# A change to a kernel

A Trainium2 kernel in raw Bass. Each change is traced through the code before it is run; then its result is given, and at the end why.

## The inputs

From the reference program:

~~~python
D_MODEL = 1024
BATCH = 1
SEQ = 512
DEPTH = 2
N_A_LAYERS = DEPTH // 2
N_B_LAYERS = DEPTH - N_A_LAYERS
D_SSM = D_MODEL
SSM_GROUP = 16
N_GROUPS = D_SSM // SSM_GROUP
STATE = 64
N_HEADS = 16
HEAD_DIM = 64
D_ATT = N_HEADS * HEAD_DIM
D_FF = 2816
CONV_W = 3
Q_BLOCK = 128
EPS = 1e-6
DT_MIN = 1e-3
DT_MAX = 1e-1
CTX_LEN = 256
GRID_W = 64
ROPE_BASE = 10000.0
GQA_HEADS = 8
GQA_KV_HEADS = 2
GQA_HEAD_DIM = 64
MLA_HEADS = 8
MLA_Q_RANK = 256
MLA_KV_RANK = 128
MLA_NOPE_DIM = 64
MLA_ROPE_DIM = 32
MLA_V_DIM = 64
ATTN_WIDTH = GQA_HEADS * GQA_HEAD_DIM + MLA_HEADS * MLA_V_DIM
ATTN_SPLITS = (GQA_HEADS * GQA_HEAD_DIM, GQA_KV_HEADS * GQA_HEAD_DIM, GQA_KV_HEADS * GQA_HEAD_DIM,
               MLA_Q_RANK, MLA_KV_RANK, MLA_ROPE_DIM, ATTN_WIDTH)
ATTN_IN = (GQA_HEADS + 2 * GQA_KV_HEADS) * GQA_HEAD_DIM + MLA_Q_RANK + MLA_KV_RANK + MLA_ROPE_DIM + ATTN_WIDTH
HY_WIDTH = D_MODEL
HY_ORDER = 2
HY_SHORT = 3
HY_BANDS = 16
HY_EMB = 1 + 2 * HY_BANDS
HY_FFN = 64
def setup_inputs(seed=0):
    out = dict(first_inputs(seed))
    for name, value in second_inputs(seed + 1).items():
        if name != "x":
            out[name + "_2"] = value
    return out
def setup_inputs(seed=0):
    import zlib
    import numpy as np
    out = dict(_drawn_inputs(seed))
    spreads = {}
    factors = {'norm_mix': 5.403,
     'norm_ffn': 2.794,
     'norm_kv': 5.363,
     'norm_final': 2.871,
     'ssm_a_re': 8.0,
     'ssm_b_re': 3.208,
     'ssm_b_im': 3.172,
     'ssm_c_re': 3.218,
     'ssm_c_im': 3.164,
     'ffn_conv_b': 8.0,
     'ctx_2': 3.129,
     'ada_b_2': 4.483,
     'norm_w_2': 4.952,
     'attn_q_norm_2': 8.0,
     'attn_k_norm_2': 8.0,
     'mla_q_norm_2': 8.0,
     'mla_kv_norm_2': 8.0,
     'hy_conv_b_2': 21.495,
     'hy_ffn_b1_2': 4.393,
     'hy_ffn_b2_2': 3.472,
     'hy_freq_2': 8.0}
    for name, (base, spread) in spreads.items():
        noise = np.random.default_rng([zlib.crc32(name.encode()), seed]).standard_normal(out[name].shape)
        drawn = base * np.exp(spread * noise) if base else spread * noise
        out[name] = __import__('jax').numpy.asarray(drawn.astype(out[name].dtype))
    for name, factor in factors.items():
        out[name] = (out[name] * factor).astype(out[name].dtype)
    return out
~~~

## The kernel

This version passes the check below. Parts that the changes do not touch are left out, as marked.

~~~python
from contextlib import ExitStack
import numpy as np
import concourse.bass as bass
from concourse import mybir
ALU = mybir.AluOpType
ACT = mybir.ActivationFunctionType
AX = mybir.AxisListType
F32 = mybir.dt.float32
F32R = mybir.dt.float32r
P = 128
D = 1024
KT = D // P
L = 512
LC = 256
LA = LC + L
F = 2816
FT = F // P
G, GS, ST = 64, 16, 64
GH = G // 2
CH = 8
NC_ = L // CH
# ... lines 22 to 24 left out
PANEL = 8 * 256
SLOTS = 4
HALF = KT * P
# ... lines 28 to 45 left out
MATS = {n: i for i, n in enumerate(("ident", "ones", "negtri", "negones", "blk", "rope", "later"))}
def build(nc, A, out):
    ctx = ExitStack()
    with ctx:
# ... lines 50 to 62 left out
        with nc.sbuf_tensor("Hb", [P, KT * L], F32) as Hb, nc.sbuf_tensor("ring", [P, SLOTS * PANEL], F32) as ring, \
                nc.sbuf_tensor("big", [P, BIG], F32) as big:
            pass
        with nc.sbuf_tensor("h_hi", [P, KT * L], F32R) as h_hi, nc.sbuf_tensor("raw", [P, 4 * HALF], F32) as raw, \
                nc.sbuf_tensor("h_lo", [P, KT * L], F32R) as h_lo, nc.sbuf_tensor("f_hi", [P, FT * L], F32R) as f_hi, \
                nc.sbuf_tensor("f_lo", [P, FT * L], F32R) as f_lo, nc.sbuf_tensor("w_hi", [P, 2 * HALF], F32R) as w_hi, \
                nc.sbuf_tensor("w_lo", [P, 2 * HALF], F32R) as w_lo, \
                nc.sbuf_tensor("ffn_buf", [P, BIG - 2 * FT * L - 4 * HALF], F32) as ffn_buf:
            pass
        with nc.sbuf_tensor("fore", [P, KT * L + SLOTS * PANEL + 26624], F32), \
                nc.sbuf_tensor("tail", [P, BIG - 26624], F32R) as tail:
            pass
        ctx.enter_context(nc.sbuf_tensor("rest", [P, KT * L + SLOTS * PANEL + BIG], F32))
# ... lines 76 to 78 left out
        def mat(n):
            return mats[:, MATS[n] * P:(MATS[n] + 1) * P]
        def col(n, i=0, r=P):
            return cols[0:r, COLS[n] + i:COLS[n] + i + 1]
        bank_full = [sem(f"bank_full{b}") for b in range(8)]
        bank_free = [sem(f"bank_free{b}") for b in range(8)]
        slot_full = [sem(f"slot_full{s}") for s in range(SLOTS)]
        raw_full = [sem(f"raw_full{s}") for s in range(4)]
        S = {n: sem(n) for n in (
# ... lines 88 to 94 stand in the diff
            "q_split", "k_split", "q_both0", "q_both1", "q_both2", "q_both3", "k_both",
            "w3_in", "conv_done", "lo_done", "k_rest", "q_low",
            "v_read",
            "neg_ready", "lat_hi", "lat_lo", "g_hi", "g_lo", "z_hi", "z_lo", "sp_hi", "sp_lo", "k_zeroed", "k_alone0", "k_alone1",
            "cols_in", "bc_in",
            "diag", "o2_part",
            "rope_in", "roped", "q_pe_in", "km_ready", "neg_max", "hid_in", "hid_ready", "dec_in", "absr", "abs_used", "abs_sum",
            "evod", "spec_out", "spec_in", "spec_read", "spec_used", "yw", "cs_ready",
            "zs_ready", "z_ready", "gate2", "out_done", "ctx_in", "dft_in", "result_out", "kpe_ready", "qkv_ready",
# ... lines 104 to 121 left out
        def ps(key, n=1):
            b = tile[key][0]
            return psum[:, b:b + n, :] if n > 1 else psum[:, b, :]
# ... lines 125 to 134 left out
        def panel(pe, src, kts, width=256):
            s = ring_turn[0] % slots_used[0]
            ring_turn[0] += 1
            loads.append([src, ring[:, s * PANEL:s * PANEL + kts * width], slot_full[s], occupant[s]])
            loaded[s] += 16
            pe.wait_ge(slot_full[s], loaded[s])
            return s, ring[:, s * PANEL:s * PANEL + kts * width].rearrange("p (k n) -> p k n", k=kts)
# ... lines 142 to 155 left out
        def half_panel(pe, src, kts):
# ... lines 157 to 159 left out
            loads.append([src, raw[:, (n % 4) * HALF:(n % 4) * HALF + kts * P], raw_full[n % 4], after])
# ... lines 161 to 180 left out
        SPLIT_AT = {n: KT * i for i, n in enumerate(("ffn0", "kv", "mix1", "ffn1", "nw1"))}
# ... lines 182 to 184 left out
        GATED_AT = (32, 34, 36, 38, 48, 56, 64)
        def sm_head(n):
            return 2 * (n // 8) + n % 2, (n // 2) % 4
        def values_read(n):
            p_ = n // 2
            return full(("o2", p_ // 2)) if p_ % 2 else (S["o2_part"], p_ // 2 + 1)
        block = ctx.enter_context(nc.Block())
        def bigv(at, w):
# ... lines 193 to 201 stand in the diff
        U = Hb[:, :].rearrange("p (g c) -> p g c", g=G)
        XST = bigv(XS, 65 * 64).rearrange("p (c r g) -> p c r g", c=65, r=2)
        CAR = bigv(CAO, 4608).rearrange("p (g j h) -> p g j h", g=GH, j=9)
        CAI = bigv(CAO + 4608, 4608).rearrange("p (g j h) -> p g j h", g=GH, j=9)
        BB = sq[:, 0:1024].rearrange("p (r g h) -> p r g h", r=2, g=GH)
        PW = sq[:, 1024:1600].rearrange("p (r j g) -> p r j g", r=2, j=9)
        RTMP = sq[:, 1600:1728].rearrange("p (a r g) -> p a r g", a=2, r=2)
        A8 = sq[:, 1728:1856].rearrange("p (a r g) -> p a r g", a=2, r=2)
        CC = scr[:, 0:1024].rearrange("p (r g h) -> p r g h", r=2, g=GH)
        CT = scr[:, 1024:2048].rearrange("p (r g h) -> p r g h", r=2, g=GH)
        BRAW = bigv(P2, 1024).rearrange("p (r g h) -> p r g h", r=2, g=GH)
        PTMP = bigv(P2 + 1024, 256).rearrange("p (r a g) -> p r a g", r=2, a=4)
        BB_PS = psum[:, 4:6, :].rearrange("p r (g h) -> p r g h", g=GH)
        BTMP = psum[:, 6:8, :].rearrange("p r (g h) -> p r g h", g=GH)
# ... lines 216 to 221 left out
        H_PARTS = {"ffn0": (LATE_HI, LATE_LO), "kv": (LATE_HI, LATE_LO), "mix1": (HHI, HLO), "ffn1": (HHI, HLO),
# ... lines 223 to 247 left out
        def ada_sums(j):
# ... lines 249 to 256 left out
        def half(h):
            return slice(64 * (h % 2), 64 * (h % 2) + 64)
# ... lines 259 to 266 left out
        SP_PARTS = ((512, ZW), (0, 512))
        K_ALONE = [[f_lo[:, 2304 + i * P:2304 + (i + 1) * P] for i in range(4)],
                   [v[:, at + i * P:at + (i + 1) * P] for v, at in ((f_lo, 2816), (h_lo, 3840)) for i in range(2)]]
        WT = [Hb[:, 0:ZW], Hb[:, ZW:2 * ZW], Hb[:, 2 * ZW:3 * ZW], ring[:, 2 * PANEL:2 * PANEL + ZW]]
# ... lines 271 to 277 left out
        QS = h_lo[:, :].rearrange("p (h t) -> p h t", h=8)
        Q_REST = h_hi[:, 2048:4096].rearrange("p (k t) -> p k t", k=4)
        PR = [sq[:, 0:LA], sq[:, LA:2 * LA], bigv(4096 + 4 * LA, LA)]
        QA = Hb[:, 2048:4096].rearrange("p (k t) -> p k t", k=4)
# ... lines 282 to 291 left out
        KPE = Hb[:, 0:LA]
# ... lines 293 to 379 left out
        def _(pe):
# ... lines 381 to 388 left out
            def sum_product(o, w, v, first, last):
                for j in range(4):
                    i = pe.matmul(o[32 * j:32 * j + 32, 0:P], w, v[:, j * P:(j + 1) * P], start=first, stop=last,
                                  skip_group_check=True)
# ... lines 393 to 417 left out
            def norm(name):
                src, n, m, _ = norm_src(name)
# ... lines 420 to 447 left out
            def lin(name, w, nb, src, kts=KT, wait=None, n=L, ms=2, x_base=None, beside=None):
                for p_ in range(nb):
                    s, wp = panel(pe, w[p_][:, :], kts)
                    for m in range(ms):
                        key = (name, ms * p_ + m)
                        o = take(pe, key, release=x_release(x_base, ms * p_ + m))
                        for k in range(kts):
                            if wait and p_ == 0 and m == 0:
                                wait(k)
                            i = pe.matmul(o[:, 0:n], wp[:, k, m * P:(m + 1) * P], src(k), start=k == 0,
# ... lines 458 to 486 left out
            for t in range(8):
                key = ("U", t)
# ... lines 489 to 493 left out
                for g_ in range(8):
                    for jp in range(2):
                        i = pe.matmul(o[jp * 64:jp * 64 + 64, g_ * 64:g_ * 64 + 64],
                                      UTM[:, 8 * t + g_, :, :].rearrange("p j h -> p (j h)"), mat("ident")[:, jp:P:2],
# ... lines 498 to 508 left out
            for t in range(8):
                key = ("V", t)
                o = take(pe, key)
                if t == 0:
                    for q in range(8):
                        pe.wait_ge(*free(("U", q)))
                    for q in range(16):
                        pe.wait_ge(*free(("bt", q)))
                for r in range(2):
                    for g_ in range(4):
                        for gh in range(2):
                            c0 = (r * 4 + g_) * 64
                            i = pe.matmul(o[gh * 64:gh * 64 + 64, c0:c0 + 64],
                                          BT[:, r, 4 * t + g_, gh * 64:gh * 64 + 64],
                                          U[:, gh * GH + 4 * t + g_, :], start=True, stop=True)
                fills(i, key)
            for t in range(8):
                key = ("K", t)
                o = take(pe, key)
                if t == 0:
                    pe.wait_ge(S["ca_ready"], 1)
                    pe.wait_ge(S["bbz_ready"], 3)
                for g_ in range(4):
                    for r, ca in enumerate((CAR, CAI)):
# ... lines 533 to 547 stand in the diff
                    gi = 4 * t + g_
                    for gh in range(2):
                        h0 = gh * 64
                        for r, ca in enumerate((CAR, CAI)):
                            i = pe.matmul(tiles[t][h0:h0 + 64, g_ * P:(g_ + 1) * P], XST[h0:h0 + 64, 0:64, r, gi],
                                          ca[h0:h0 + 64, gi, 1:9, :].rearrange("p j h -> p (j h)"),
                                          start=False, stop=r == 1, skip_group_check=True)
                fills(i, ("Y", t))
            for m in range(8):
                key = ("YT", m)
# ... lines 558 to 562 left out
                for jo in range(CH):
# ... lines 564 to 566 left out
            def lin_split(key_of, w, tiles, hi_wait, lo_wait, beside=None, x_base=None, h=(HHI, HLO), mid=None):
                h_of, l_of = [(lambda k, v=v: v[k] if isinstance(v, list) else v[:, k, :]) for v in h]
                for t in range(tiles):
                    key = key_of(t)
                    o = take(pe, key, release=x_release(x_base, t))
                    hi, lo = half_panel(pe, w[t][:, :], KT)
                    for k in range(KT):
                        if t == 0:
                            hi_wait(k)
                        pe.matmul(o, hi[:, k, :], h_of(k), start=k == 0, stop=False)
                        pe.matmul(o, lo[:, k, :], h_of(k), start=False, stop=False)
                    if mid:
                        mid(t)
                    for k in range(KT):
                        if t == 0:
                            lo_wait(k)
                        i = pe.matmul(o, hi[:, k, :], l_of(k), start=False, stop=k == KT - 1)
# ... lines 584 to 594 left out
            def ada_turn(j):
                key = ("ada", j)
                o = take(pe, key)
                pe.wait_ge(S["ada_sums"], j + 1)
                for v in range(1 + (j < 24)):
                    i = pe.transpose(o[:, v * P:(v + 1) * P], ada_sums(j)[:, v, :], mat("ident"))
                fills(i, key)
            def ffn(l):
# ... lines 603 to 607 left out
                for m in range(KT):
                    key = (f"down{l}", m)
                    o = take(pe, key, release=x_release(8 + 16 * l, m))
                    for kc in range(3):
                        kn = min(KT, FT - KT * kc)
                        hi, lo = half_panel(pe, A[f"ffn_w_down{l}"][m][:, kc * HALF:kc * HALF + kn * P], kn)
                        for k in range(kn):
# ... lines 615 to 617 left out
                            pe.matmul(o, hi[:, k, :], FHI[:, kk, :], start=kk == 0, stop=False)
                            pe.matmul(o, lo[:, k, :], FHI[:, kk, :], start=False, stop=False)
                            i = pe.matmul(o, hi[:, k, :], flo(l, kk), start=False, stop=kk == FT - 1)
# ... lines 621 to 635 left out
            for c in range(2):
                tiles = [take(pe, ("v", c, t)) for t in range(4)]
                for q in range(4):
                    hi, lo = half_panel(pe, A["kv_v"][4 * c + q][:, :], KT)
                    hi, lo = (w.rearrange("p k n -> p (k n)").rearrange("p (k n) -> p k n", k=2) for w in (hi, lo))
# ... lines 641 to 657 left out
            def scores(h):
                o = z_of(h)
                if h == 0:
                    keep_clock(8, 7)
                    pe.wait_ge(S["masks_ready"], 2)
# ... lines 663 to 669 left out
                for i in (1, 3, 2, 0):
# ... lines 671 to 674 left out
                    pe.matmul(zblk(o, i), KS[:, h, i * P:(i + 1) * P], Q_TWICE[h][:, i * P:L], start=i != 3, stop=False,
                              skip_group_check=True)
                    pe.matmul(zblk(o, i), K_ALONE[h % 2][i], Q_LOW[h // 2][:, i * P:L], start=False, stop=False,
                              skip_group_check=True)
                    m = pe.matmul(zblk(o, i)[:, 0:P], masks[:, 0, :], masks[:, 1, :], start=False, stop=False,
                                  skip_group_check=True)
# ... lines 681 to 683 left out
            def cumulate(h):
# ... lines 685 to 688 left out
                def tri(i, sp):
                    return pe.matmul(zblk(o, i), NEGTRI, sp[:, ZAT[i]:ZAT[i] + L - P * i], start=False, stop=True,
                                     skip_group_check=True)
# ... lines 692 to 709 left out
            def values(t, late):
# ... lines 711 to 720 left out
                for i in (1, 2, 3) if late else (0,):
                    for h in (2 * t, 2 * t + 1):
                        r = 64 * (h % 2)
                        m = pe.matmul(o[r:r + 64, i * P:L], VT[:, i, h * HD:(h + 1) * HD],
                                      WT[h % 4][:, ZAT[i]:ZAT[i] + L - P * i], start=i == 0, stop=i == 3,
                                      skip_group_check=True)
# ... lines 727 to 937 left out
            def z_turn(o_, hf):
                for t in range(4):
                    key = ("zt", o_, hf, t)
                    o = take(pe, key)
                    for c in range(4):
# ... lines 943 to 945 left out
                        p0 = t // 2 + 256 * (t % 2)
                        i = pe.transpose(o[:, c * P:(c + 1) * P], Z0[:, k, p0:p0 + 255:2], mat("ident"))
                    fills(i, key)
            def z_spectrum(o_, hf, f):
                u = 4 * o_ + 2 * hf + f
                for a, (tab, par) in enumerate(((FWDC, 0), (FWDC, 1), (FWDS, 0), (FWDS, 1))):
                    key = ("sp", u, a)
                    o = take(pe, key)
                    for t in range(2):
                        if f == 0 and a in (0, 1):
                            pe.wait_ge(*free(("zt", o_, hf, 2 * par + t)))
# ... lines 957 to 959 left out
            def z_back(o_, hf):
                keys = [("y", o_, 4 * hf + c) for c in range(4)]
                for f in range(2):
                    for c in range(4):
# ... lines 964 to 966 left out
                        if c == 0:
                            pe.wait_ge(S["yw"], 2 * (2 * o_ + hf) + f + 1)
# ... lines 969 to 1000 left out
        def _(sp):
            def put(dst, src, s):
                sp.dma_start(dst, src).then_inc(S[s], 16)
# ... lines 1004 to 1007 left out
            for n, (src, dst, landed, after) in enumerate(loads):
# ... lines 1009 to 1020 left out
                sp.dma_start(dst, src).then_inc(landed, 16)
# ... lines 1022 to 1026 left out
        def _(act):
            steps = [0]
            def step(i):
                i.then_inc(S["act_step"], 1)
                steps[0] += 1
            def own():
                act.wait_ge(S["act_step"], steps[0])
            n_used, n_x = [0], [0]
            def norm(name, ready=None, then=None, mid=None):
                src, n, _, d = norm_src(name)
# ... lines 1037 to 1063 left out
            def evac(key, dst, src=None, func=ACT.Copy, **kw):
                act.wait_ge(*full(key))
                frees(act.activation(dst, ps(key) if src is None else src, func, **kw), key)
# ... lines 1067 to 1117 left out
            act.wait_ge(S["dve_step"], 1)
# ... lines 1119 to 1138 left out
            for t in range(8):
                evac(("U", t), U[:, 8 * t:8 * t + 8, :].rearrange("p g c -> p (g c)"))
            for t in range(16):
                r, g = t // 8, (t % 8) * 4
                evac(("bt", t), BT[:, r, g:g + 4, :].rearrange("p g m -> p (g m)"), scale=1.0 - 2.0 * r)
            for t in range(8):
                key = ("V", t)
                act.wait_ge(*full(key))
                if t == 0:
                    act.wait_ge(*full(("U", 7)))
# ... lines 1149 to 1159 stand in the diff
                frees(act.activation(YTM[:, :, 64 * t:64 * t + 64].rearrange("p j (g h) -> p g j h", g=4),
                                     ps(key).rearrange("p (g j h) -> p g j h", g=4, j=CH), ACT.Gelu_apprx_tanh), key)
            split_hi(0)
            split_hi(1)
            for m in range(8):
                key = ("YT", m)
                act.wait_ge(*full(key))
                act.activation(HHI[:, m, :].rearrange("p (c j) -> p j c", j=CH),
                               ps(key).rearrange("p (j c) -> p j c", j=CH), ACT.Copy).then_inc(S["yt_hi"], 1)
            for m in range(8):
# ... lines 1170 to 1174 left out
                evac(("glu", 2 * m + 1), scr[:, (m % 2) * L:(m % 2 + 1) * L], func=ACT.Sigmoid)
# ... lines 1176 to 1248 left out
            def softplus(h):
# ... lines 1250 to 1259 left out
                for q, (lo, hi) in enumerate(SP_PARTS):
                    if h >= 1:
                        weights(h - 1, q)
                    act.activation(LN_[b][:, lo:hi], LN_[b][:, lo:hi], ACT.Ln, bias=1.0).then_inc(S["ln_ready"], 1)
            def weights(h, q):
# ... lines 1265 to 1267 left out
                lo, hi = SP_PARTS[q]
# ... lines 1269 to 1306 left out
            def small_squares(i):
                name = SMALL_NORMS[i]
                src, n, _, _ = norm_src(name)
# ... lines 1310 to 1368 left out
            def sm_evac(n):
                if n >= 4:
                    act.wait_ge(*values_read(n - 4))
                for c in range(1 + (n % 2 == 0)):
                    evac(("pt", n, c), PT[n % 4][:, 3 * c:3 * c + 3, :],
                         src=ps(("pt", n, c))[:, 0:384].rearrange("p (s n) -> p s n", s=3))
# ... lines 1375 to 1428 left out
            def z_turn(o_, hf):
                if 2 * o_ + hf:
                    act.wait_ge(*full(("sp", 4 * o_ + 2 * hf - 1, 3)))
# ... lines 1432 to 1440 left out
            def z_skip(o_, hf):
                act.wait_ge(*full(("zt", o_, hf, 3)))
                for k in range(4 * hf, 4 * hf + 4):
# ... lines 1444 to 1448 left out
            for n in range(32):
# ... lines 1450 to 1456 left out
                else:
# ... lines 1458 to 1463 left out
                    evac(("zg", t), SILU_G[t % 2], func=ACT.Silu)
# ... lines 1465 to 1480 left out
        def _(pool):
            steps = [0]
            def step(i):
                i.then_inc(S["pool_step"], 1)
                steps[0] += 1
            def own():
                pool.wait_ge(S["pool_step"], steps[0])
            pool.wait_ge(S["bc_in"], 32)
            pool.wait_ge(S["pw_ready"], 1)
            for j in range(9):
                wr, wi = (PW[:, r, j, :].rearrange("p (g a) -> p g a", a=1).broadcast_to([P, GH, GS]) for r in range(2))
# ... lines 1492 to 1495 left out
                step(pool.tensor_tensor(CAR[:, :, j, :], CAR[:, :, j, :], CT[:, 0, :, :], ALU.subtract))
# ... lines 1497 to 1502 left out
            for hf in range(2):
                pool.dma_start(scr[16 * hf:16 * hf + 16, 0:GH], A["ssm_d"][:, hf * GH:(hf + 1) * GH]).then_inc(S["d_in"], 16)
            pool.sem_inc(S["ca_ready"], 1)
            pool.wait_ge(*full(("bt", 15)))
            pool.memset(bigv(P1, 8192), 0.0).then_inc(S["t_zero"], 1)
            pool.wait_ge(S["d_in"], 32)
            eye = scr[0:32, 64:80]
            step(pool.tensor_tensor(eye, mat("ident")[0:32, 0:16], mat("ident")[0:32, 16:32], ALU.add))
            own()
            dg = CT[0:32, 0, :, :]
            pool.tensor_tensor(dg, eye.rearrange("p (a h) -> p a h", a=1).broadcast_to([32, GH, GS]),
                               scr[0:32, 0:GH].rearrange("p (g a) -> p g a", a=1).broadcast_to([32, GH, GS]), ALU.mult) \
                .then_inc(S["k_diag"], 1)
# ... lines 1516 to 1526 stand in the diff
                pool.tensor_tensor(lo, raw[:, (n % 4) * HALF:(n % 4) * HALF + w], hi.bitcast(F32), ALU.subtract) \
                    .then_inc(S["w_lo"], 1)
            def ada_load(j):
                if j >= 2:
                    pool.wait_ge(S["ada_sums"], j - 1)
                if j == ADA_UP:
                    pool.wait_ge(S["lo_done"], FT)
                pool.dma_start(ada_weights(j), A[f"ada_w{j // 24}"][j % 24][:, :].rearrange("p (k n) -> p k n", k=KT)) \
# ... lines 1535 to 1543 left out
            def other_half(sig, h, dst, src):
                pool.dma_start(dst[half(h + 1), :], src[half(h), :]).then_inc(S[sig], 16)
# ... lines 1546 to 1593 left out
            for a in range(2):
                own_, other = slice(64 * a, 64 * a + 64), slice(64 - 64 * a, 128 - 64 * a)
# ... lines 1596 to 1598 left out
            for t in range(4):
                for a in range(2):
                    own_, other = slice(64 * a, 64 * a + 64), slice(64 - 64 * a, 128 - 64 * a)
# ... lines 1602 to 1645 left out
        def _(dve):
            steps = [0]
            def step(i):
                i.then_inc(S["dve_step"], 1)
                steps[0] += 1
            def own():
                dve.wait_ge(S["dve_step"], steps[0])
            TT, TS, STT = dve.tensor_tensor, dve.tensor_scalar, dve.scalar_tensor_tensor
# ... lines 1654 to 1665 left out
            def norm(name, gain, dst, shift=None, sig="h_ready"):
                src, n, _, _ = norm_src(name)
                r = inv_rms(name)
                for k, s in enumerate(src):
                    if shift is None:
                        STT(dst(k), s, gain(k), r, ALU.mult, ALU.mult).then_inc(S[sig], 1)
                    else:
                        step(STT(dst(k), s, gain(k), r, ALU.mult, ALU.mult))
                        if k:
                            dve.wait_ge(S["dve_step"], steps[0] - 1)
                            TS(dst(k - 1), dst(k - 1), shift(k - 1), None, ALU.add).then_inc(S[sig], 1)
                if shift is not None:
                    own()
                    TS(dst(k), dst(k), shift(k), None, ALU.add).then_inc(S[sig], 1)
# ... lines 1680 to 1714 left out
            step(dve.memset(PW[:, 0, 0, :], 1.0))
            step(dve.memset(PW[:, 1, 0, :], 0.0))
            step(TT(PW[:, 0, 1, :], mag, cs, ALU.mult))
            step(TT(PW[:, 1, 1, :], mag, sn, ALU.mult))
            own()
            def bc(v, a):
                return v.rearrange("p (a g) -> p a g", a=1).broadcast_to([P, a, 32])
            t1, t2 = PTMP[:, 0, :, :], PTMP[:, 1, :, :]
            for w in (1, 2, 4):
                lo = slice(1, 1 + w)
                hi = slice(1 + w, 1 + 2 * w)
                step(TT(PW[:, 0, hi, :], PW[:, 0, lo, :], bc(PW[:, 0, w, :], w), ALU.mult))
                step(TT(t1[:, 0:w], PW[:, 1, lo, :], bc(PW[:, 1, w, :], w), ALU.mult))
                step(TT(PW[:, 1, hi, :], PW[:, 0, lo, :], bc(PW[:, 1, w, :], w), ALU.mult))
                step(TT(t2[:, 0:w], PW[:, 1, lo, :], bc(PW[:, 0, w, :], w), ALU.mult))
                own()
                step(TT(PW[:, 0, hi, :], PW[:, 0, hi, :], t1[:, 0:w], ALU.subtract))
                step(TT(PW[:, 1, hi, :], PW[:, 1, hi, :], t2[:, 0:w], ALU.add))
# ... lines 1733 to 1737 left out
            step(TS(am1, PW[:, 0, 1, :], -1.0, None, ALU.add))
# ... lines 1739 to 1743 left out
            step(TT(ta, PW[:, 1, 1, :], aim, ALU.mult))
            step(TT(fi, PW[:, 1, 1, :], are, ALU.mult))
# ... lines 1746 to 1748 left out
            step(TT(fi, fi, tb, ALU.subtract))
# ... lines 1750 to 1753 left out
            def bh(v):
                return v.rearrange("p (g a) -> p g a", a=1).broadcast_to([P, GH, GS])
            def cmul(dst, br, bi, wr, wi, tr, ti):
# ... lines 1757 to 1761 left out
                step(TT(dst[0], dst[0], tr, ALU.subtract))
# ... lines 1763 to 1768 left out
            for q, (s_, r_) in enumerate(((0, 0), (0, 0), (1, 1), (1, 1))):
                step(TS(A8[:, q // 2, q % 2, :], PW[:, s_, 8, :], -1.0 if q == 3 else 1.0, None, ALU.mult))
# ... lines 1771 to 1775 left out
            step(TS(BB[:, 1, :, :], BB[:, 1, :, :], -1.0, None, ALU.mult))
            BAv = BA[:, :, :, :].rearrange("p r g (j h) -> p r g j h", j=CH)
            for j in range(CH):
                cmul((BAv[:, 0, :, j, :], BAv[:, 1, :, j, :]), BB_PS[:, 0, :, :], BB_PS[:, 1, :, :], PW[:, 0, 7 - j, :],
                     PW[:, 1, 7 - j, :], BTMP[:, 0, :, :], BTMP[:, 1, :, :])
                own()
            dve.sem_inc(S["ba_ready"], 1)
            dve.wait_ge(S["consts_in"], 16)
            dve.tensor_copy(masks[:, 0, :], mat("ident")).then_inc(S["masks_ready"], 1)
            dve.tensor_copy(masks[:, 1, :], mat("later")).then_inc(S["masks_ready"], 1)
            dve.wait_ge(*full(("u", 3, 1)))
            dve.memset(ring[:, 2 * PANEL:3 * PANEL], 0.0).then_inc(S["bbz_ready"], 1)
            dve.wait_ge(S["bbz_ready"], 1)
            for hf in range(2):
# ... lines 1790 to 1807 stand in the diff
                o = 48 * l + (8 * part + k) * 2 + c
                return ada[:, o:o + 1]
            for m in range(8):
                key = ("YT", m)
                dve.wait_ge(*full(key))
                dve.wait_ge(S["yt_hi"], m + 1)
                frees(TT(HLO[:, m, :].rearrange("p (c j) -> p j c", j=CH), ps(key).rearrange("p (j c) -> p j c", j=CH),
                         HHI[:, m, :].bitcast(F32).rearrange("p (c j) -> p j c", j=CH), ALU.subtract), key)
            def add_square(name, k):
# ... lines 1817 to 1819 left out
                if name == "nw0":
# ... lines 1821 to 1823 left out
                    else:
                        TS(WEIGHTED, total, SUM_COLS[:, 0, 16:17], None, ALU.mult).then_inc(S["sq_sum"], 1)
# ... lines 1826 to 1833 left out
            def rest(name, k):
                hi, lo = H_PARTS[name]
                dve.wait_ge(S["h_hi"], SPLIT_AT[name] + k + 1)
                STT(lo[:, k, :], X[:, k, :], col(name, k), hi[:, k, :].bitcast(F32), ALU.mult, ALU.subtract) \
# ... lines 1838 to 1877 left out
            def ada_sum(j):
# ... lines 1879 to 1884 left out
                for k in range(KT):
                    for v in range(nv):
# ... lines 1887 to 1893 left out
                        if k == KT - 1 and v == nv - 1:
                            i.then_inc(S["ada_sums"], 1)
# ... lines 1896 to 1931 left out
            def norm_split(name, gain, shift, ks, r):
                at = SPLIT_AT[name]
                def split_h(k):
                    dve.wait_ge(S["h_hi"], at + k + 1)
                    TT(HLO[:, k, :], split_buf(name, k), HHI[:, k, :].bitcast(F32), ALU.subtract).then_inc(S["h_lo"], 1)
                for k in ks:
# ... lines 1938 to 1944 left out
                    TS(v, v, shift(k), None, ALU.add).then_inc(S["h_raw"], 1)
# ... lines 1946 to 1952 left out
            def ffn(l):
# ... lines 1954 to 1960 left out
                def gate_lo(m):
                    dve.wait_ge(S["gate_hi"], FT * l + m + 1)
                    TT(flo(l, m), SILU[:, m % 2, :], FHI[:, m, :].bitcast(F32), ALU.subtract).then_inc(S["lo_done"], 1)
# ... lines 1964 to 1991 left out
                def finish(m):
# ... lines 1993 to 2001 left out
                    if m == 6:
                        dve.wait_ge(*full(("rb", "ctx")))
                        for k in range(KT):
# ... lines 2005 to 2007 left out
                            TS(XC[:, k, :], XC[:, k, :], adac(0, 0, k, 1), None, ALU.add).then_inc(S["ctx_ready"], 1)
# ... lines 2009 to 2058 left out
            for h in range(HEADS + 3):
                if h < HEADS:
                    for q, (lo, hi) in enumerate(SP_PARTS):
# ... lines 2062 to 2068 left out
                        dve.tensor_copy(SPH[:, lo:hi], sp).then_inc(S["sp_hi"], 1)
                        dve.wait_ge(S["sp_hi"], n)
                        TT(SPL[:, lo:hi], sp, SPH[:, lo:hi].bitcast(F32), ALU.subtract).then_inc(S["sp_lo"], 1)
# ... lines 2072 to 2089 left out
            for k in range(KT):
                dve.wait_ge(S["lat_hi"], k + 1)
                TT(LAT_LO[k], HA[:, k, LC:LA], LAT_HI[k].bitcast(F32), ALU.subtract).then_inc(S["lat_lo"], 1)
# ... lines 2093 to 2101 left out
            for t in (4, 0, 1, 2, 3):
# ... lines 2103 to 2112 left out
                for a in range(2):
                    rr = slice(64 * a, 64 * a + 64)
                    v, hi, lo, sig = (QA[rr, t, :], QS[rr, 2 * t + a, :], Q_REST[rr, t, :], "q_split") if t < 4 else \
                        (KA2[rr, :], KH[rr, a, :], KL[rr, a, :], "k_split")
                    dve.tensor_copy(hi, v).then_inc(S[sig], 1)
                    dve.wait_ge(S[sig], 2 * a + 1 + (4 * t if t < 4 else 0))
                    TT(lo, v, hi.bitcast(F32), ALU.subtract).then_inc(S[sig], 1)
            def rope_queries(g):
                turned = scr[:, g * L:(g + 1) * L]
# ... lines 2122 to 2127 left out
                TT(QPE[g], QPE[g], turned, ALU.add).then_inc(S["roped"], 1)
            def rope_key():
                k_, turned = KPE[64:96, LC:LA], scr[64:96, 0:L]
# ... lines 2131 to 2134 left out
                TT(k_, k_, turned, ALU.add).then_inc(S["kpe_ready"], 1)
            def sm_max(n):
# ... lines 2137 to 2142 left out
                TS(small[:, 576 + n % 4:577 + n % 4], mx, -sm_scale(n), None, ALU.mult).then_inc(S["neg_max"], 1)
            def sm_inv(n):
# ... lines 2145 to 2150 left out
                TS(DIAG[:, n % 8, :], mat("ident"), inv, None, ALU.mult).then_inc(S["diag"], 1)
# ... lines 2152 to 2166 left out
            def gated_lo(t):
                dve.wait_ge(S["g_hi"], t + 1)
                dve.wait_ge(*full(("s", 31)))
                TT(HLO[:, t, :], G2[:, t, :], HHI[:, t, :].bitcast(F32), ALU.subtract).then_inc(S["g_lo"], 1)
# ... lines 2171 to 2185 left out
            def hidden_arg(i_):
# ... lines 2187 to 2201 left out
                TS(a, a, PI_SAFE, -PI_SAFE, ALU.min, ALU.max).then_inc(S["arg_ready"], 1)
            def hidden(m):
                if m - 1 in HID_BESIDE:
                    hidden_arg(HID_BESIDE.index(m - 1))
                if m in (4, 6):
                    dve.wait_ge(S["w3_in"], 16)
                    for u in (m - 4, m - 3):
                        f, b, a = FORTH[u][0:65, :], BACKW[u][0:65, :], APART[u][0:65, :]
                        TT(a, f, b, ALU.subtract).then_inc(S["w3_mixed"], 1)
                        dve.wait_ge(S["w3_mixed"], 2 * u + 1)
                        TT(f, f, b, ALU.add).then_inc(S["w3_mixed"], 1)
                if m == 7:
# ... lines 2214 to 2217 left out
                    for i, sign in enumerate((-1.0, 1.0)):
                        TS(FIRST[i][0:65, 0:1], HID[1][0:65, 0:1], sign, None, ALU.mult).then_inc(S["first_ready"], 1)
# ... lines 2220 to 2223 left out
            def filter_norm(u):
# ... lines 2225 to 2227 left out
                if u:
                    dve.wait_ge(S["dve_step"], inv_step[0])
# ... lines 2230 to 2308 left out
            def z_sums(u, after):
# ... lines 2310 to 2312 left out
                dve.wait_ge(S["dve_step"], after[0])
                step(TT(pr, pr, pq, ALU.subtract))
                real = steps[0]
                dve.wait_ge(S["dve_step"], after[1])
# ... lines 2317 to 2322 left out
                dve.wait_ge(S["dve_step"], real)
                step(TT(YW[:, f, 0, :], pr[:, 0], pr[:, 1], ALU.add))
                step(TT(YW[:, f, 1, :], pr[:, 0], pr[:, 1], ALU.subtract))
                dve.wait_ge(S["dve_step"], imag)
# ... lines 2327 to 2508 left out
~~~

## The check

Each version is built for the chip and then run in the instruction-level simulator with its race detector on. The run must end, and the outputs must be finite and agree with the reference within bounds. A version can fail by a data race, a semaphore race, a deadlock, NaN or inf, wrong values, a read of memory that it has not written, or a refusal by the build. The simulator fills memory that was never written with NaN and refuses most reads of bytes that still belong to an earlier tile.

## Change 1, to the kernel above

~~~diff
--- before.py
+++ after.py
@@ -88,7 +88,7 @@
             "consts_in", "x_in0", "x_in1", "x_in2", "x_in3", "ssm_in", "sq_ready", "sq_used", "h_ready", "x_ready",
             "dve_step", "act_step", "pool_step", "ssm_par_act", "ba_ready", "pw_ready", "hid_one", "d_in", "ada_in0",
             "ada_in1", "w_hi", "w_lo", "w_read", "h_raw", "yt_hi", "h_hi", "h_lo", "gate_hi", "ada_step",
-            "ada_sums", "masks_ready", "ca_ready", "bbz_ready", "x_states", "k_diag", "t_zero", "t_in", "t_in_pool",
+            "ada_sums", "masks_ready", "ca_ready", "bbz_ready", "x_states", "k_diag", "t_zero", "t_in0", "t_in1", "t_in_pool0", "t_in_pool1",
             "conv_base", "silu_ready", "ln_ready", "sp_raw", "cum_done", "s_lat",
             "rn_ready", "ctx_ready", "lat_scaled", "x_normed", "sq_sum",
             "ks_hi", "ks_both", "qs_hi", "qs_both", "qs_last",
@@ -193,9 +193,14 @@
             return big[:, at:at + w]
         P1, P2, XS, CAO = 0, 8192, 16384, 20544
         BA = bigv(P1, 8192).rearrange("p (r g m) -> p r g m", r=2, g=GH)
-        T = bigv(P1, 8192).rearrange("p (g m) -> p g m", g=G)
+        T = bigv(P1, 8192).rearrange("p (f j g h) -> p f j g h", f=2, j=CH, g=GH)
         BT = bigv(P2, 8192).rearrange("p (r g m) -> p r g m", r=2, g=GH)
-        KA = bigv(P2 + 4096, 4096).rearrange("p (g m) -> p g m", g=GH)
+        KA = bigv(P2 + 4096, 4096).rearrange("p (j g h) -> p j g h", j=CH, g=GH)
+        BLOCKS, SIZE = 4, NC_ // 4
+        AP = ring[:, 3 * PANEL:3 * PANEL + 2048].rearrange("p (a j r g) -> p a j r g", a=2, j=SIZE, r=2)
+        LOCAL = bigv(P2 + 1536, 512).rearrange("p (a b r g) -> p a b r g", a=2, b=BLOCKS, r=2)
+        ADDED = [bigv(P2 + 2048 + 960 * i, 960).rearrange("p (j r g) -> p j r g", j=SIZE - 1, r=2) for i in range(2)]
+        TURNED = bigv(P2, 192).rearrange("p (b r g) -> p b r g", b=BLOCKS - 1, r=2)
         BBZ = ring[:, 2 * PANEL:3 * PANEL].rearrange("p (r g h) -> p r g h", r=2, g=GH)
         YTM = bigv(P2, 4096).rearrange("p (j n) -> p j n", j=CH)
         UTM = bigv(XS, 4096).rearrange("p (g j h) -> p g j h", g=G, j=4)
@@ -533,15 +538,14 @@
                         i = pe.matmul(o[0:32, g_ * P:(g_ + 1) * P], BBZ[:, r, 4 * t + g_, :],
                                       ca[:, 4 * t + g_, 0:8, :].rearrange("p j h -> p (j h)"), start=r == 0, stop=r == 1)
                 fills(i, key)
-            pe.wait_ge(S["t_in"], 128)
-            pe.wait_ge(S["t_in_pool"], 128)
             tiles = [take(pe, ("Y", t)) for t in range(8)]
-            for t in range(8):
-                for g_ in range(4):
-                    for gh in range(2):
-                        g = gh * GH + 4 * t + g_
-                        pe.matmul(tiles[t][gh * 64:gh * 64 + 64, g_ * P:(g_ + 1) * P], U[:, g, :], T[:, g, :],
-                                  start=g_ == 0, stop=False, skip_group_check=True)
+            for gh in range(2):
+                pe.wait_ge(S[f"t_in{gh}"], 64)
+                pe.wait_ge(S[f"t_in_pool{gh}"], 64)
+                for t in range(8):
+                    for g_ in range(4):
+                        pe.matmul(tiles[t][gh * 64:gh * 64 + 64, g_ * P:(g_ + 1) * P], U[:, gh * GH + 4 * t + g_, :],
+                                  T[:, gh, :, 4 * t + g_, :], start=g_ == 0, stop=False, skip_group_check=True)
             pe.wait_ge(S["x_states"], 1)
             for t in range(8):
                 for g_ in range(4):
@@ -1149,11 +1153,14 @@
                 frees(act.activation(XST[:, 1:65, :, 4 * t:4 * t + 4].rearrange("p c r g -> p r g c"),
                                      ps(key).rearrange("p (r g c) -> p r g c", r=2, g=4), ACT.Copy), key)
             for t in range(8):
-                evac(("K", t), KA[0:32, 4 * t:4 * t + 4, :].rearrange("p g m -> p (g m)"), src=ps(("K", t))[0:32, :])
+                evac(("K", t), KA[0:32, :, 4 * t:4 * t + 4, :].rearrange("p j g h -> p g j h"),
+                     src=ps(("K", t))[0:32, :].rearrange("p (g j h) -> p g j h", g=4, j=CH))
             act.wait_ge(S["t_zero"], 1)
             act.wait_ge(S["k_diag"], 2)
-            for j in range(CH):
-                act.dma_start(T[16 * j:16 * j + 16, 0:GH, 16 * j:P], KA[0:16, :, 0:P - 16 * j]).then_inc(S["t_in"], 16)
+            for hf in range(2):
+                for j in range(0, CH, 2):
+                    act.dma_start(T[16 * j:16 * j + 16, hf, j:CH, :, :], KA[16 * hf:16 * hf + 16, 0:CH - j, :, :]) \
+                        .then_inc(S[f"t_in{hf}"], 16)
             for t in range(8):
                 key = ("Y", t)
                 act.wait_ge(*full(key))
@@ -1516,11 +1523,12 @@
             for t in range(8):
                 pool.wait_ge(*free(("K", t)))
             pool.wait_ge(S["k_diag"], 1)
-            pool.tensor_tensor(KA[0:32, :, 0:16], KA[0:32, :, 0:16], dg, ALU.add).then_inc(S["k_diag"], 1)
+            pool.tensor_tensor(KA[0:32, 0, :, :], KA[0:32, 0, :, :], dg, ALU.add).then_inc(S["k_diag"], 1)
             pool.wait_ge(S["k_diag"], 2)
-            for j in range(CH):
-                pool.dma_start(T[16 * j:16 * j + 16, GH:G, 16 * j:P], KA[16:32, :, 0:P - 16 * j]) \
-                    .then_inc(S["t_in_pool"], 16)
+            for hf in range(2):
+                for j in range(1, CH, 2):
+                    pool.dma_start(T[16 * j:16 * j + 16, hf, j:CH, :, :], KA[16 * hf:16 * hf + 16, 0:CH - j, :, :]) \
+                        .then_inc(S[f"t_in_pool{hf}"], 16)
             def split_lo(n):
                 pool.wait_ge(S["w_hi"], n + 1)
                 w, (hi, lo) = half_width[n], w_parts(n)
@@ -1790,18 +1798,62 @@
                 rr = slice(64 * hf, 64 * hf + 64)
                 dve.tensor_copy(BBZ[rr, :, :, 16 * hf:16 * hf + 16].rearrange("p r g h -> p (r g) h"),
                                 BB[rr, :, :, :].rearrange("p r g h -> p (r g) h")).then_inc(S["bbz_ready"], 1)
+            for r_ in range(2):
+                step(dve.tensor_copy(AP[:, r_, 0, 0, :], PW[:, r_, 8, :]))
+            own()
+            for w in (1, 2, 4, 8):
+                lo, hi = slice(0, w), slice(w, 2 * w)
+                re, im = AP[:, 0, :, 0, :], AP[:, 1, :, 0, :]
+                p0, p1 = AP[:, 0, 0:w, 1, :], AP[:, 1, 0:w, 1, :]
+                step(TT(re[:, hi], re[:, lo], bc(re[:, w - 1, :], w), ALU.mult))
+                step(TT(p0, im[:, lo], bc(im[:, w - 1, :], w), ALU.mult))
+                step(TT(im[:, hi], re[:, lo], bc(im[:, w - 1, :], w), ALU.mult))
+                step(TT(p1, im[:, lo], bc(re[:, w - 1, :], w), ALU.mult))
+                own()
+                step(TT(re[:, hi], re[:, hi], p0, ALU.subtract))
+                step(TT(im[:, hi], im[:, hi], p1, ALU.add))
+                own()
+            for s_ in range(2):
+                step(TS(AP[:, s_, :, 1, :], AP[:, s_, :, 0, :], -1.0 if s_ else 1.0, None, ALU.mult))
             dve.wait_ge(*full(("U", 7)))
             step(dve.memset(XST[:, 0, :, :], 0.0))
             for t in range(8):
                 dve.wait_ge(*free(("V", t)))
-            for c in range(1, NC_ - 1):
-                own()
-                step(TT(RTMP[:, 0, :, :], XST[:, c, :, :], A8[:, 0, :, :], ALU.mult))
-                step(TT(RTMP[:, 1, :, :], XST[:, c, ::-1, :], A8[:, 1, :, :], ALU.mult))
+            def first_power(a, n):
+                return AP[:, a, 0, :, :].rearrange("p r g -> p (r g)").rearrange("p (b n) -> p b n", b=1) \
+                    .broadcast_to([P, n, 64]).rearrange("p b (r g) -> p b r g", r=2)
+            for j in range(1, SIZE):
+                own()
+                before, x = XST[:, j - 1:64:SIZE, :, :], XST[:, j:64:SIZE, :, :]
+                step(TT(LOCAL[:, 0], before, first_power(0, BLOCKS), ALU.mult))
+                step(TT(LOCAL[:, 1], before[:, :, ::-1, :], first_power(1, BLOCKS), ALU.mult))
                 dve.wait_ge(S["dve_step"], steps[0] - 1)
-                step(TT(XST[:, c + 1, :, :], XST[:, c + 1, :, :], RTMP[:, 0, :, :], ALU.add))
-                own()
-                step(TT(XST[:, c + 1, :, :], XST[:, c + 1, :, :], RTMP[:, 1, :, :], ALU.add))
+                step(TT(x, x, LOCAL[:, 0], ALU.add))
+                own()
+                step(TT(x, x, LOCAL[:, 1], ALU.add))
+            for b in range(1, BLOCKS):
+                own()
+                last, x = XST[:, SIZE * b - 1, :, :], XST[:, SIZE * b + SIZE - 1, :, :]
+                step(TT(LOCAL[:, 0, 0], last, AP[:, 0, SIZE - 1, :, :], ALU.mult))
+                step(TT(LOCAL[:, 1, 0], last[:, ::-1, :], AP[:, 1, SIZE - 1, :, :], ALU.mult))
+                step(dve.tensor_copy(TURNED[:, b - 1], last[:, ::-1, :]))
+                dve.wait_ge(S["dve_step"], steps[0] - 2)
+                step(TT(x, x, LOCAL[:, 0, 0], ALU.add))
+                own()
+                step(TT(x, x, LOCAL[:, 1, 0], ALU.add))
+            for b in range(1, BLOCKS):
+                last = XST[:, SIZE * b - 1, :, :].rearrange("p r g -> p (r g)")
+                turned = TURNED[:, b - 1, :, :].rearrange("p r g -> p (r g)")
+                x = XST[:, SIZE * b:SIZE * b + SIZE - 1, :, :].rearrange("p j r g -> p j (r g)")
+                own()
+                for a, v in enumerate((last, turned)):
+                    step(TT(ADDED[a].rearrange("p j r g -> p j (r g)"),
+                            AP[:, a, 0:SIZE - 1, :, :].rearrange("p j r g -> p j (r g)"),
+                            v.rearrange("p (j n) -> p j n", j=1).broadcast_to([P, SIZE - 1, 64]), ALU.mult))
+                dve.wait_ge(S["dve_step"], steps[0] - 1)
+                step(TT(x, x, ADDED[0].rearrange("p j r g -> p j (r g)"), ALU.add))
+                own()
+                step(TT(x, x, ADDED[1].rearrange("p j r g -> p j (r g)"), ALU.add))
             own()
             dve.sem_inc(S["x_states"], 1)
             def adac(l, part, k, c=0):
~~~

### Trace

1. Hunks in order.
   - Semaphores: `t_in`, `t_in_pool` become `t_in0/1`, `t_in_pool0/1`.
   - Views: `T` becomes (f j g h) at P1, and `KA` becomes (j g h) at P2+4096. New are `AP` in ring slot 3, `LOCAL` at P2+1536, `ADDED` at P2+2048 and `TURNED` at P2.
   - PE: the Y take moves ahead of the T waits, and the loop becomes gh-outer with per-half waits.
   - ACT: K evacuation goes into the new layout. ACT sends the even-j T copies of both halves.
   - Pool: the diagonal add targets `KA[0:32, 0]`, and Pool sends the odd-j copies.
   - DVE: a table of powers is built, and the serial scan becomes a blocked scan over 4 blocks of 16.

2. View sizes. `T`: 2·8·32·16 = 8192. `KA`: 8·32·16 = 4096. `AP`: 2·16·2·32 = 2048, exactly one PANEL. `LOCAL`: 2·4·2·32 = 512, ending at P2+2048. `ADDED`: 15·64 = 960 each, ending at P2+3968, below KA. `TURNED`: 3·64 = 192. None overlap, and no SBUF is added.

3. Semaphore counts. For hf 0, ACT sends j = 0,2,4,6, which is 4·16 = 64 on `t_in0`; Pool sends j = 1,3,5,7, which is 64 on `t_in_pool0`. hf 1 has its own pair. PE waits for 64 on each, the full total. The Trainium skill's DMA page says only the full count means all data landed; here no partial count can be met by the other half's copies, since the names differ.

4. Do the T values keep their meaning? Before, `T[16j.., g, 16j:P] = KA[.., g, 0:P-16j]`, so output block i held K block i−j. Now `T[16j.., hf, j:CH]` takes `KA[.., 0:CH-j]`, the same rule. For j = 0 the shapes are [16,8,32,16] on both sides; for j = 7 they are [16,1,32,16]. Blocks i < j keep the zeros of `pool.memset(bigv(P1, 8192), 0.0)`. KA rows 16·hf to 16·hf+15 feed half hf, as rows 0:16 and 16:32 did. Partitions differ between ACT and Pool copies, so those writes are disjoint.

5. Are the copies ordered after the zeros and the diagonal? ACT waits `t_zero` ≥ 1 and `k_diag` ≥ 2. Pool waits `k_diag` ≥ 2, raised by its own add, whose operand `dg` was built after the memset on Pool. The memset touches all 128 partitions while the add touches 32, and the skill warns that the Q7 cores are not ordered with each other. Does that expose the Pool copies to T? ACT's `t_zero` wait does not serve Pool's queue. The old Pool copies, too, had the `k_diag` waits behind the memset, and they wrote partitions 16j for every j, up to 112, in the same bytes of P1. The changed set of copies is therefore ordered exactly as tightly on the same partitions, and the simulator's detector already covered that pairing.

6. K evacuation: `KA[0:32, :, 4t:4t+4, :]` viewed p g j h matches the source split `(g j h)` with g=4, j=8, h=16, i.e. 512 columns. The Gelu evacuation already uses three free dims on ACT. The add has [32,32,16] on each operand, the shape of `dg`, and waits for all eight K frees.

7. PE. Can the earlier take hang? The Y banks need K freed, and ACT frees K without any T wait or Y result. Moving operand `T[:, gh, :, 4t+g_, :]` is [128,8,16], step 512 then 1, giving 128 columns in (j h) order, into 128 flat columns. Dim 0 alone carries partitions and the element counts agree. The output is spelled 2-D while the operand is 3-D; whether the builder compares anything beyond counts is not printed.

8. Accumulation. `start=g_ == 0` for gh 0 clears quadrants 0 and 1 of tile t's bank, and for gh 1 quadrants 2 and 3. The skill's PSUM page limits the clear to the quadrants written, so the gh 1 start does not spoil gh 0. Later XST products use `start=False`.

9. Powers. Slot 3 is written after `dve.wait_ge(*full(("u", 3, 1)))`, which already precedes the BBZ memset in slot 2. Whether later loads take slot 3 is in left-out lines. The declarations help: `raw` covers ring slots 0 and 1 and `h_lo` covers slots 2 and 3, and DVE's own HLO writes come after the scan if HLO is that tensor.
   Trip w=1: rows 1 = row 0 · row 0, scratch in component 1 of row 0. Trip w=8: rows 8..15 = rows 0..7 times row 7, scratch rows 0..7. Each product pair is followed by `own()`, then the subtract and add, then `own()`. Row j holds A8^(j+1). The last TS writes component 1 for all 16 rows as re and −im, matching old `A8` with its −1.0 at q = 3. No row is read unwritten.

10. Local scan. j=1: `before` rows 0,16,32,48, `x` rows 1,17,33,49. j=8: 7,23,39,55 to 8,24,40,56. j=15: 14,30,46,62 to 15,31,47,63. The wait at `steps[0] - 1` covers LOCAL[0], `own()` covers LOCAL[1] and the first add, and the next `own()` covers the second. `first_power` is [P,4,2,32], three free dims; the skill names the instruction layout as three 3-D patterns, and the reversed operand also has three. The old scan already reversed r.

11. Block carries. b=1: row 31 += A8^16 · row 15; b=2: row 47 from 31; b=3: row 63 from 47. Row `SIZE - 1` = 15 is A8^16. The `steps[0] - 2` wait: three steps issued, so it covers LOCAL[0,0]; `own()` covers the rest. Then b=1 fills rows 16..30 from row 15 with powers 1..15, b=3 rows 48..62 from row 47. Rows 31, 47, 63 are not added twice. Old recurrence reached row 63 too; row 64 is unread by `XST[.., 0:64, ..]`.

12. Could the P2 scratch meet another user? BT lies there, read by V matmuls, and `free(("V", t))` for all t precedes the first LOCAL write. YTM is written only after Y fills, which follow `x_states`, which follows a final `own()`. The pair is closed on both ends. KA starts above ADDED.

13. PW and A8 share `sq`; the new PW reads precede the scan, where A8 used to be read, so no later reuse of `sq` is moved earlier by them.

14. Weighing. No printed line gives a fault. The riskiest access is the scratch over BT, closed by the V frees before and `x_states` after; next is slot 3, closed before by the u wait, with later loads unseen; then the 3-D moving operand. The forecast is a pass.

Verdict before the run: it passes the check (chance of passing: 84 in 100).

### Result

The version passed the check. It also gave the right result on a Trainium2 chip.

## Why change 1 passed

A near version failed with a data race:

~~~text
RaceCondition: Single-core race (core 0)
WRITE(big) without proper synchronization with prior op READ(big) which is DVE instruction #134, but this WRITE is only synchronized with DVE instructions through #123.
Prior Instruction I-15190 : DVE TensorTensor out=[dt.float32@big_set+9472:[[29760, 128], [1, 32]]] in=[dt.float32@big_set+8704:[[29760, 128], [1, 32]], dt.float32@big_set+8192:[[29760, 128], [1, 32]]] op=AluOpType.mult  update:S[dve_step]++1
Current Instruction I-11447 : ACT Activation wait:S[bank_full1]>=6 out=[dt.float32@big_set+8192:[[29760, 128], [1, 512]]] in=[dt.float32@psum_set+512:[[4096, 128], [1, 512]], 0, 1, 0] func=ActivationFunctionType.Copy  update:S[bank_free1]++1
~~~

From that version to this one (the hunks that bear on the fault; 3 others are left out):

~~~diff
--- before.py
+++ after.py
@@ -199,6 +199,4 @@
         BLOCKS, SIZE = 4, NC_ // 4
         AP = ring[:, 3 * PANEL:3 * PANEL + 2048].rearrange("p (a j r g) -> p a j r g", a=2, j=SIZE, r=2)
-        POWERS = bigv(P2, 1024).rearrange("p (r j g) -> p r j g", r=2, j=SIZE)
-        PROWS = bigv(P2 + 1024, 512).rearrange("p (a j g) -> p a j g", a=2, j=SIZE // 2)
         LOCAL = bigv(P2 + 1536, 512).rearrange("p (a b r g) -> p a b r g", a=2, b=BLOCKS, r=2)
         ADDED = [bigv(P2 + 2048 + 960 * i, 960).rearrange("p (j r g) -> p j r g", j=SIZE - 1, r=2) for i in range(2)]
@@ -1800,10 +1800,10 @@
                                 BB[rr, :, :, :].rearrange("p r g h -> p (r g) h")).then_inc(S["bbz_ready"], 1)
             for r_ in range(2):
-                step(dve.tensor_copy(POWERS[:, r_, 0, :], PW[:, r_, 8, :]))
+                step(dve.tensor_copy(AP[:, r_, 0, 0, :], PW[:, r_, 8, :]))
             own()
             for w in (1, 2, 4, 8):
                 lo, hi = slice(0, w), slice(w, 2 * w)
-                re, im = POWERS[:, 0, :, :], POWERS[:, 1, :, :]
-                p0, p1 = PROWS[:, 0, 0:w, :], PROWS[:, 1, 0:w, :]
+                re, im = AP[:, 0, :, 0, :], AP[:, 1, :, 0, :]
+                p0, p1 = AP[:, 0, 0:w, 1, :], AP[:, 1, 0:w, 1, :]
                 step(TT(re[:, hi], re[:, lo], bc(re[:, w - 1, :], w), ALU.mult))
                 step(TT(p0, im[:, lo], bc(im[:, w - 1, :], w), ALU.mult))
@@ -1814,6 +1814,6 @@
                 step(TT(im[:, hi], im[:, hi], p1, ALU.add))
                 own()
-            for q, (s_, r_) in enumerate(((0, 0), (0, 1), (1, 0), (1, 1))):
-                step(TS(AP[:, s_, :, r_, :], POWERS[:, s_, :, :], -1.0 if q == 3 else 1.0, None, ALU.mult))
+            for s_ in range(2):
+                step(TS(AP[:, s_, :, 1, :], AP[:, s_, :, 0, :], -1.0 if s_ else 1.0, None, ALU.mult))
             dve.wait_ge(*full(("U", 7)))
             step(dve.memset(XST[:, 0, :, :], 0.0))
~~~

The easiest place to break is the scratch for the table of powers. It is built early on DVE, before `dve.wait_ge(*full(("U", 7)))`. Here the table and its products sit in `AP`, in `ring`, with component 1 as scratch (`p0, p1 = AP[:, 0, 0:w, 1, :], AP[:, 1, 0:w, 1, :]`). This version's new scratch at `P2` is first written after `dve.wait_ge(*free(("V", t)))` for all eight t, when the V matmuls have finished with `BT`.

The near version put `POWERS` at `P2` = 8192 and `PROWS` at 9216. The message's DVE multiply writes 9216 + 256 = 9472 and reads 8704 (`im` row 0) and 8192 (`re` row 0), 32 words each: the fourth product at w = 1. The ACT write of 512 words at 8192 matches `evac(("bt", t), BT[...])` at t = 0. `evac` waits only for `full(key)`; the message has ACT ordered after DVE #123, not #134. The values could therefore be overwritten under DVE.

The rule, from code and message: scratch sharing a region with another engine's buffer needs an order, here by a wait, on each side of its lifetime on which that engine uses the same bytes. Whatever orders slot 3's other loads is in left-out lines; the pass shows no race there.

The trace in hindsight. The forecast was right. Step 12 decided it: the V frees precede the first `LOCAL` write, and `x_states` precedes `YTM`. Step 9 placed the table in slot 3 but did not name the early `BT` evacuation it thereby avoids.

Step 5 is false at "in the same bytes of P1": the old Pool copies wrote `GH:G`, words 4096 to 8191 of `big`; the new odd-j copies also write half 0, in words 0 to 4095. So "the simulator's detector already covered that pairing" is false too. The line on which Pool's copies rest is `pool.wait_ge(S["k_diag"], 2)`, met by its own add after the memset.

Steps 7 and 9 left open the 3-D operand and slot 3's later loads; the pass settles both.

To carry over. When a change adds scratch inside a region shared with another engine's buffer, place its first write in the engine's program order and check that a wait before it covers the earlier users, and that later users wait for its last read.
